# A change to a kernel

A Trainium2 kernel in raw Bass. Each change is traced through the code before it is run; then its result is given, and at the end why.

## The inputs

From the reference program:

~~~python
D_MODEL = 1024
BATCH = 1
SEQ = 1024
DEPTH = 2
DEC_BATCH = 8
DEC_SEQ = 16
PAST_LEN = 256
CHUNK = 64
N_EVEN = (DEPTH + 1) // 2
N_ODD = DEPTH // 2
EPS = 1e-6
F32 = jnp.float32
FOX_HEADS = 8
FOX_HEAD_DIM = 64
FOX_WIDTH = FOX_HEADS * FOX_HEAD_DIM
FOX_QBLOCK = 128
FOX_F_BIAS = 4.0
ML_HEADS = 4
ML_HEAD_DIM = 128
ML_WIDTH = ML_HEADS * ML_HEAD_DIM
ML_CONV = 4
ML_F_BIAS = 3.0
GLA_HEADS = 4
GLA_DK = 128
GLA_DV = 256
GLA_KW = GLA_HEADS * GLA_DK
GLA_VW = GLA_HEADS * GLA_DV
GLA_RANK = 16
GLA_TAU = 16.0
D_FF = 4 * D_MODEL
EVEN_SPLITS = (FOX_WIDTH, FOX_WIDTH, FOX_WIDTH, FOX_HEADS,
               2 * ML_WIDTH, ML_WIDTH, ML_WIDTH, ML_HEADS, ML_HEADS)
EVEN_IN = 3 * FOX_WIDTH + FOX_HEADS + 4 * ML_WIDTH + 2 * ML_HEADS
ODD_SPLITS = (GLA_KW, GLA_KW, GLA_VW, GLA_VW, GLA_RANK)
ODD_IN = 2 * GLA_KW + 2 * GLA_VW + GLA_RANK
kernel_name = "fox_mlstm_gla_streaming_step"
_drawn_inputs = setup_inputs
def setup_inputs(seed: int = 0) -> dict:
    key = jax.random.key(seed)
    ks = iter(jax.random.split(key, 32))
    def nrm(shape, scale=1.0):
        return jax.random.normal(next(ks), shape, F32) * scale
    D = D_MODEL
    return {
        "x_prompt": nrm((BATCH, SEQ, D)),
        "x_sample": nrm((DEC_BATCH, DEC_SEQ, D)),
        "cache_fox_k": nrm((N_EVEN, DEC_BATCH, PAST_LEN, FOX_HEADS, FOX_HEAD_DIM)),
        "cache_fox_v": nrm((N_EVEN, DEC_BATCH, PAST_LEN, FOX_HEADS, FOX_HEAD_DIM)),
        "cache_fox_logf": jax.nn.log_sigmoid(FOX_F_BIAS + nrm((N_EVEN, DEC_BATCH, PAST_LEN, FOX_HEADS))),
        "state_mlstm_c": nrm((N_EVEN, DEC_BATCH, ML_HEADS, ML_HEAD_DIM, ML_HEAD_DIM), 0.5),
        "state_mlstm_n": nrm((N_EVEN, DEC_BATCH, ML_HEADS, ML_HEAD_DIM), 0.5),
        "state_mlstm_m": nrm((N_EVEN, DEC_BATCH, ML_HEADS)),
        "state_mlstm_conv": nrm((N_EVEN, DEC_BATCH, ML_CONV - 1, 2 * ML_WIDTH)),
        "state_gla_s": nrm((N_ODD, DEC_BATCH, GLA_HEADS, GLA_DK, GLA_DV)),
        "norm_mix": 1.0 + nrm((DEPTH, D), 0.05),
        "norm_ffn": 1.0 + nrm((DEPTH, D), 0.05),
        "norm_final": 1.0 + nrm((D,), 0.05),
        "w_in_even": nrm((N_EVEN, D, EVEN_IN), D ** -0.5),
        "b_fox_f": FOX_F_BIAS + nrm((N_EVEN, FOX_HEADS), 0.5),
        "conv_w_ml": nrm((N_EVEN, ML_CONV, 2 * ML_WIDTH), ML_CONV ** -0.5),
        "conv_b_ml": nrm((N_EVEN, 2 * ML_WIDTH), 0.02),
        "b_ml_i": nrm((N_EVEN, ML_HEADS), 0.1),
        "b_ml_f": ML_F_BIAS + nrm((N_EVEN, ML_HEADS), 0.5),
        "g_ml": 1.0 + nrm((N_EVEN, ML_WIDTH), 0.05),
        "w_in_odd": nrm((N_ODD, D, ODD_IN), D ** -0.5),
        "w_gla_a2": nrm((N_ODD, GLA_RANK, GLA_KW), GLA_RANK ** -0.5),
        "b_gla_a": nrm((N_ODD, GLA_KW), 0.02),
        "g_gla": 1.0 + nrm((N_ODD, GLA_VW), 0.05),
        "w_out": nrm((DEPTH, D, D), D ** -0.5),
        "w_ff1": nrm((DEPTH, D, D_FF), D ** -0.5),
        "w_ff2": nrm((DEPTH, D_FF, D), D_FF ** -0.5),
    }
def setup_inputs(seed=0):
    import zlib
    import numpy as np
    out = dict(_drawn_inputs(seed))
    spreads = {}
    factors = {'cache_fox_logf': 2.783, 'b_gla_a': 5.824, 'g_gla': 3.23}
    for name, (base, spread) in spreads.items():
        noise = np.random.default_rng([zlib.crc32(name.encode()), seed]).standard_normal(out[name].shape)
        drawn = base * np.exp(spread * noise) if base else spread * noise
        out[name] = __import__('jax').numpy.asarray(drawn.astype(out[name].dtype))
    for name, factor in factors.items():
        out[name] = (out[name] * factor).astype(out[name].dtype)
    return out
~~~

## The kernel

This version passes the check below. Parts that the changes do not touch are left out, as marked.

~~~python
from contextlib import ExitStack
import numpy as np
import concourse.bass as bass
from concourse import mybir
F32 = mybir.dt.float32
F32R = mybir.dt.float32r
ALU = mybir.AluOpType
ACT = mybir.ActivationFunctionType
AX = mybir.AxisListType
P = 128
D = 1024
KC = D // P
SEQ, NSEQ, STEP, PAST = 1024, 8, 16, 256
T = SEQ + NSEQ * STEP
NT = T // P
PT = SEQ // P
GN = T // 3
FH, FD = 8, 64
MH, MD = 4, 128
GH, GK, GV = 4, 128, 256
TAPS = 4
FF = 4 * D
SLAB = 2048
COLS = 256
EPS = 1e-6
BIG = 1e30
TAU = 16.0
LEVELS = [64, 32, 16, 8, 4, 2, 1]
UNIT = 4672
# ... lines 30 to 32 left out
C_ID, C_MQ, C_MC, C_MB, C_ONE, C_MW, C_IND, C_C16 = 0, 128, 256, 384, 512, 640, 880, 888
# ... lines 34 to 43 left out
    wide = np.full((P, 240), -BIG, np.float32)
# ... lines 45 to 48 left out
    sel = np.zeros((P, 8, P), np.float32)
# ... lines 50 to 68 left out
def streaming_step(nc, i, o, scratch, park_mo, park_mv, park_gv, park_cb):
    ctx = ExitStack()
    with ctx:
        def sb(name, shape):
            return ctx.enter_context(nc.sbuf_tensor(name, shape, F32))
        def sem(name):
            return ctx.enter_context(nc.semaphore(name))
# ... lines 76 to 79 left out
        def span(start, end, of=pairs):
            q = start // (2 * UNIT)
            assert end <= (q + 1) * 2 * UNIT
            return of[q][:, start - q * 2 * UNIT:end - q * 2 * UNIT]
        raw = sb("raw", [P, 2, SLAB])
        at_split = -(-nc.sbuf_base // 32) * 32
        lend = sb("lend", [P, 4 * SLAB])
        split = nc.alloc_sbuf_tensor_at("split", [P, 2, 2, SLAB], F32R, offset=at_split)
        masks = sb("masks", [P, C_N])
        sel = sb("sel", [P, 8, P])
        spare = sb("spare", [P, 2048])
# ... lines 91 to 96 left out
        ps = ctx.enter_context(nc.psum_tensor("ps", [P, 8, 512], F32))
# ... lines 98 to 102 left out
        def unit(k, n=4608, at=0):
            return span(k * UNIT + at, k * UNIT + at + n)
        def fm(k, chunks=4):
            return unit(k, chunks * T).rearrange("p (c t) -> p c t", c=chunks)
        def tm(k, width):
            return unit(k, NT * width).rearrange("p (n w) -> p n w", n=NT)
        def mask(c, n=P):
            return masks[:, c:c + n]
        ident = mask(C_ID)
# ... lines 112 to 115 left out
        lfT = few(NT * 8).rearrange("p (n h) -> p n h", n=NT)
        ssum, rstd = few(NT), few(NT)
        eps = few(1)
        stat = few(32)
        conv_w = params[:, 0:32].rearrange("p (j c) -> p j c", j=TAPS)
        conv_b, g_ml, b_gla, g_gla = params[:, 32:40], params[:, 40:44], params[:, 44:48], params[:, 48:56]
        pe_stage, act_stage, dve_stage, pool_stage = (sem(n) for n in ("pe_stage", "act_stage", "dve_stage", "pool_stage"))
# ... lines 123 to 139 stand in the diff
        fv_in = [sem("fv_in0"), sem("fv_in1")]
# ... lines 141 to 168 stand in the diff
        def slabs_of(w, at, n):
            return [columns(w, at + COLS * c) for c in range(n)]
# ... lines 171 to 175 left out
        OUT0 = len(first_slabs)
# ... lines 177 to 205 left out
        def enter(eng, stage):
            for s in (pe_stage, act_stage, dve_stage, pool_stage):
                eng.wait_ge(s, stage)
# ... lines 209 to 213 left out
        def wide(k):
            return span(k * UNIT, k * UNIT + NT * D)
# ... lines 216 to 224 left out
        MQ, MK, FK, FQ = fm(4), fm(5), fm(6), fm(7)
        FV, MO = tm(0, 512), fm(6)
# ... lines 227 to 234 left out
        GQ, GKT, GG, GVT, CB = fm(6), fm(7), features(2), tokens(0), fm(4)
        CB_, CTMP = fm(2), fm(3)
# ... lines 237 to 514 left out
        def mlp_dve(dve, layer, x, hid):
# ... lines 516 to 535 left out
            def final_tiles(add):
                for n in range(NT + 1):
# ... lines 538 to 542 left out
                    m = n - 1
# ... lines 544 to 550 stand in the diff
        base2 = 2 * UNIT
        F_LOG, F_TMP, F_SUM = spare[32:40, 0:T], glrow[32:40, :], sel.rearrange("p h t -> p (h t)")[32:40, :]
# ... lines 553 to 556 left out
        RESET = glrow[:, :]
# ... lines 558 to 576 left out
        place = [base2]
# ... lines 578 to 593 stand in the diff
        (WT,), GB, AT, QG, KW = (take_heads(n) for n in (1, 2, 2, 2, 2))
        CN = take(MH * 129).rearrange("p (h d) -> p h d", h=MH)
# ... lines 596 to 599 left out
        NROW, NOUT, NB = take(128), take(128), take(512)
        NCOL, NNEW, NGATE = take(32), take(4), take(40)
        assert place[0] <= base2 + 2 * UNIT
        CRAW = [unit(0, 1024, 1024 * h) for h in range(2)] + [spare[:, 1024 * h:1024 * (h + 1)] for h in range(2)]
        CRAW = [row.rearrange("p (b d) -> p b d", b=NSEQ) for row in CRAW]
        QGB = [lend[:, T:T + NSEQ * 144], unit(4, NSEQ * 144, 1024)]
# ... lines 606 to 612 left out
        place[0] = 5 * UNIT
# ... lines 614 to 627 left out
        RING = []
# ... lines 629 to 648 left out
        QEB = lend[:, 3584:3584 + NSEQ * 144]
# ... lines 650 to 652 left out
        def starts(n):
            return slice(SEQ, T, STEP) if n else slice(0, SEQ, P)
# ... lines 655 to 663 left out
        def _(sp):
# ... lines 665 to 676 left out
            def tokens_in(x):
                for g in range(3):
# ... lines 679 to 681 left out
                    if g == 0:
                        sp.wait_ge(param_in, 16 * 6)
# ... lines 684 to 690 stand in the diff
                        sp.wait_ge(fkT_taken, t + 1)
# ... lines 692 to 712 stand in the diff
                    tokens_in(tokens(2))
            def mlp(layer, base):
                w1 = i["w_ff1"][layer].rearrange("(k p) (b n) -> b p k n", p=P, n=COLS)
                w2 = i["w_ff2"][layer].rearrange("(b k p) n -> b p k n", p=P, k=HC)
                with sp.Fori(0, BLOCKS) as blk:
                    for j, w in ((0, w1), (1, w1), (2, w2), (3, w2)):
                        n = base + j
                        sp.wait_ge(lo_ready, blk * 4 + (n - 1))
                        src = w[bass.ds(blk * 2 + j, 1)] if j < 2 else w[bass.ds(blk, 1), :, :, (j - 2) * 512:(j - 1) * 512]
                        src = src.rearrange("o p k n -> (o p) k n")
# ... lines 723 to 740 left out
        def _(pool):
# ... lines 742 to 770 left out
            def all_pieces_out(n):
                for r in range(3):
                    pool.wait_ge(piece_out[r], 16 * (n // 3))
            def sums_row(h):
                pool.dma_start(FNROW[head_rows(h)[1]], F_SUM[h:h + 1, :]).then_inc(rows_in[h % 2], 16)
# ... lines 776 to 782 stand in the diff
                    for c in (2 * m - 16, 2 * m - 15):
                        pool.wait_ge(fm_taken, 16 + c + 1)
                        pool.dma_start(park_mo[:, c], GATE_ST[c % 2]).then_inc(row_out[c % 2], 16)
# ... lines 786 to 820 left out
            for h in range(1, FH):
# ... lines 822 to 825 left out
                if h + 2 < FH:
                    pool.wait_ge(f_qz, h + 2)
# ... lines 828 to 853 stand in the diff
                if n >= 2:
                    pool.wait_ge(m_o, n - 1)
                pool.tensor_tensor(QG[n % 2], MQ[:, :, n * P:(n + 1) * P], GB[n % 2], ALU.mult).then_inc(m_q, 1)
            def heads_scaled(n):
# ... lines 858 to 860 left out
                pool.tensor_tensor(HST[n], NUM[n % 2][:, :, 0:128], HSC[:, n].unsqueeze(2).broadcast_to([P, MH, MD]),
                                   ALU.mult).then_inc(h_hs, 1)
            gated_queries(0)
# ... lines 864 to 876 stand in the diff
# ... lines 877 to 898 left out
# ... lines 899 to 915 stand in the diff
            leave(pool, pool_stage)
            enter(pool, S_GLA)
            pool.memset(SS.rearrange("p h v -> p (h v)"), 0.0).then_inc(l_sn, 1)
            def differences(n, levels):
                cb = CB[:, :, n * P:(n + 1) * P]
# ... lines 921 to 949 left out
            for n in range(PT):
# ... lines 951 to 953 left out
# ... lines 954 to 960 stand in the diff
# ... lines 961 to 983 left out
            for n in range(NT):
                pool.wait_ge(y_ready, n + 1)
# ... lines 986 to 992 stand in the diff
            pe.wait_ge(param_in, 16 * 6)
            pe.transpose(ps[:, 0, 0:56], unit(0, P)[0:56, :], ident[0:56, 0:56]).then_inc(par_tr, 1)
# ... lines 995 to 1092 left out
            for n in range(PT):
                for c in range(4):
                    last = pe.transpose(ps[:, n, c * P:(c + 1) * P], otok[:, n, c * P:(c + 1) * P], ident)
# ... lines 1096 to 1149 stand in the diff
                    pe.wait_ge(m_dm, n)
                if n >= 4:
# ... lines 1152 to 1173 stand in the diff
                    last = pe.transpose(ps[:, bank, h * P:(h + 1) * P], HST[n][:, h], ident)
# ... lines 1175 to 1376 left out
        def _(act):
# ... lines 1378 to 1395 left out
            def silu(j):
                act.wait_ge(conv_done, j + 1)
                one = act.activation(conv_out(j), conv_out(j), ACT.Silu)
# ... lines 1399 to 1405 stand in the diff
                act.wait_ge(fm_ready, j + 1)
# ... lines 1407 to 1487 left out
            for j, (h, q) in enumerate(fox_jobs):
# ... lines 1489 to 1495 left out
                src = ps[:, 2 * (j % 2):2 * (j % 2) + 2, :].rearrange("p b k -> p (b k)")[:, 0:w]
                act.activation(PR[j % 2][:, 0:w], src, ACT.Exp, bias=stat[:, 4 + j % 4:5 + j % 4],
                               accum_out=stat[:, 8 + j % 4:9 + j % 4]).then_inc(f_p, 1)
            for n in range(PT):
                act.wait_ge(f_ot, n + 1)
                act.activation(FQ[:, :, n * P:(n + 1) * P], ps[:, n, :].rearrange("p (c t) -> p c t", c=4), ACT.Copy)
            leave(act, act_stage)
# ... lines 1503 to 1522 stand in the diff
                    seq_keys(b + 2)
# ... lines 1524 to 1530 stand in the diff
                act.wait_ge(m_dm, n + 1)
# ... lines 1532 to 1601 left out
            for j in range(1, 5):
# ... lines 1603 to 1605 left out
                act.activation(as_groups(GQ[:, j - 1]), group(j), ACT.Copy, scale=GK ** -0.5).then_inc(fm_taken, 1)
            for m in range(4):
# ... lines 1608 to 1614 stand in the diff
                act.activation(CTMP[:, m], CTMP[:, m], ACT.Ln, bias=1.0).then_inc(a_e, 1)
                if m % 2 == 0:
                    hi_of(act, GATES1 + 4 + m // 2)
                act.wait_ge(fm_ready, 20 + j + 2)
# ... lines 1619 to 1625 stand in the diff
                    hi_of(act, GG0 + 1 + c // 2)
# ... lines 1627 to 1689 left out
        def _(dve):
            own = [0]
            def after(ins):
                link(dve, dve_own, own, ins)
# ... lines 1694 to 1800 left out
                    output(j - 1, inverted)
# ... lines 1802 to 1850 stand in the diff
                dve.tensor_tensor(WT, ps[:, 0, :].rearrange("p (h t) -> p h t", h=MH),
# ... lines 1852 to 1862 stand in the diff
                for h in range(MH):
                    last = dve.tensor_scalar(KW[n % 2][:, h], ps[:, 3, h * P:(h + 1) * P], WT[:, h, P - 1:P], None, ALU.mult)
                last.then_inc(m_kw, 1)
# ... lines 1866 to 1872 left out
            def ml_mean(n):
# ... lines 1874 to 1877 left out
                after(dve.scalar_tensor_tensor(out=DEN[:, n], in0=DEN[:, n], scalar=EPS, in1=DEN[:, n], op0=ALU.mult, op1=ALU.mult))
                dve.wait_ge(m_sq, n + 1)
# ... lines 1880 to 1886 stand in the diff
                    last = dve.scalar_tensor_tensor(out=v, in0=ps[:, bank, h * P:(h + 1) * P], scalar=g_ml[:, h:h + 1], in1=v,
# ... lines 1888 to 1907 left out
# ... lines 1908 to 1914 stand in the diff
                                QG[PT % 2][:, h].rearrange("p (b t) -> p b t", b=NSEQ)).then_inc(c_qg, 1)
# ... lines 1916 to 1953 left out
# ... lines 1954 to 1960 stand in the diff
                                         op1=ALU.min).then_inc(a_cb, 1)
                dve.wait_ge(a_e, m + 1)
# ... lines 1963 to 2008 left out
# ... lines 2009 to 2015 stand in the diff
# ... lines 2016 to 2066 left out
    scratch = nc.dram_tensor("stream", (P, NT * D), F32, kind="Internal").ap()
    park_mo = nc.dram_tensor("park_mo", (P, 4, T), F32, kind="Internal").ap()
    park_mv = nc.dram_tensor("park_mv", (T, MH * MD), F32, kind="Internal").ap()
    park_gv = nc.dram_tensor("park_gv", (T, GH * GV), F32, kind="Internal").ap()
    park_cb = nc.dram_tensor("park_cb", (P, 4, T), F32, kind="Internal").ap()
# ... lines 2072 to 2074 left out
~~~

## The check

Each version is built for the chip and then run in the instruction-level simulator with its race detector on. The run must end, and the outputs must be finite and agree with the reference within bounds. A version can fail by a data race, a semaphore race, a deadlock, NaN or inf, wrong values, a read of memory that it has not written, or a refusal by the build. The simulator fills memory that was never written with NaN and refuses most reads of bytes that still belong to an earlier tile.

## Change 1, to the kernel above

~~~diff
--- before.py
+++ after.py
@@ -123,17 +123,17 @@
         dve_own, act_own, pool_own = sem("dve_own"), sem("act_own"), sem("pool_own")
         raw_in = [sem("raw_in0"), sem("raw_in1")]
         hi_ready, lo_ready, slab_begun = sem("hi_ready"), sem("lo_ready"), sem("slab_begun")
-        const_in, sel_in, param_in, gate_in, later_in, odd_in = (
-            sem(n) for n in ("const_in", "sel_in", "param_in", "gate_in", "later_in", "odd_in"))
+        const_in, param_in, gate_in, odd_in = (
+            sem(n) for n in ("const_in", "param_in", "gate_in", "odd_in"))
         gain_in = sem("gain_in")
         out_done = sem("out_done")
-        parked = sem("parked")
         par_tr, par_ev = sem("par_tr"), sem("par_ev")
         sq_done, tr_ready, tr_taken, root_ready = (sem(n) for n in ("sq_done", "tr_ready", "tr_taken", "root_ready"))
         xs_ready, x_in = sem("xs_ready"), [sem(f"x_in{r}") for r in range(3)]
         fm_ready, fm_taken, tmj_ready, tmj_taken, gate_ready = (
             sem(n) for n in ("fm_ready", "fm_taken", "tmj_ready", "tmj_taken", "gate_ready"))
-        conv_ready, conv_done = sem("conv_ready"), sem("conv_done")
+        conv_done, zeroed = sem("conv_done"), sem("zeroed")
+        Z_CONV, Z_QB, Z_QGB, Z_RESET, Z_QEB = 1, 2, 3, 5, 6
         g_raw, g_a, g_b, g_rows, g_tr, g_cols = (sem(n) for n in ("g_raw", "g_a", "g_b", "g_rows", "g_tr", "g_cols"))
         fkT_ready, fkT_taken = sem("fkT_ready"), sem("fkT_taken")
         fk_out = sem("fk_out")
@@ -141,28 +141,28 @@
         row_out = [sem("row_out0"), sem("row_out1")]
         f_qz, f_kh, f_nh, f_s, f_mx, f_p, f_pt, f_pts, f_o, f_oev, f_ot = (
             sem(n) for n in ("f_qz", "f_kh", "f_nh", "f_s", "f_mx", "f_p", "f_pt", "f_pts", "f_o", "f_oev", "f_ot"))
-        s_kt, s_kts, s_q, s_s, s_mx, s_p, s_pn, s_pt, s_pts, s_o, s_oev = (
-            sem("s_" + n) for n in ("kt", "kts", "q", "s", "mx", "p", "pn", "pt", "pts", "o", "oev"))
+        s_kt, s_kta, s_ktd, s_q, s_r, s_rows, s_s, s_mx, s_p, s_pt, s_pts, s_o, s_oev, s_ot, s_ott = (
+            sem("s_" + n) for n in ("kt", "kta", "ktd", "q", "r", "rows", "s", "mx", "p", "pt", "pts", "o", "oev", "ot", "ott"))
+        seq_in = [sem(f"seq_in{r}") for r in range(NSEQ // 2)]
         rows_in = [sem("rows_in0"), sem("rows_in1")]
         slot_moved = [sem(f"slot_moved{r}") for r in range(4)]
-        m_b, m_gl, m_s, m_kt, m_dm, m_w, m_g, m_q, m_a, m_kw, m_o, m_num, m_sq, m_u, m_cn = (
-            sem("m_" + n) for n in ("b", "gl", "s", "kt", "dm", "w", "g", "q", "a", "kw", "o", "num", "sq", "u", "cn"))
-        c_in, c_tr, c_ev, c_qg, c_kw, c_u, c_cn, c_ct, c_zero, c_o, c_out = (
-            sem("c_" + n) for n in ("in", "tr", "ev", "qg", "kw", "u", "cn", "ct", "zero", "o", "out"))
+        m_rows, m_sk, m_dm, m_w, m_g, m_q, m_a, m_kw, m_o, m_num, m_sq, m_u, m_cn = (
+            sem("m_" + n) for n in ("rows", "sk", "dm", "w", "g", "q", "a", "kw", "o", "num", "sq", "u", "cn"))
+        c_in, c_tr, c_ev, c_qg, c_kw, c_u, c_cn, c_ct, c_o, c_out = (
+            sem("c_" + n) for n in ("in", "tr", "ev", "qg", "kw", "u", "cn", "ct", "o", "out"))
         h_mean, h_root, h_hs, h_tr, h_mix = (sem("h_" + n) for n in ("mean", "root", "hs", "tr", "mix"))
         w_y, w_add = sem("w_y"), sem("w_add")
         ff_h, ff_relu, ff_sq, ff_hi, ff_lo, ff_y, ff_add = (sem("ff_" + n) for n in ("h", "relu", "sq", "hi", "lo", "y", "add"))
         norm_hi, mix_hi, mix_lo = sem("norm_hi"), sem("mix_hi"), sem("mix_lo")
         piece_out = [sem(f"piece_out{r}") for r in range(3)]
-        back_in = sem("back_in")
+        park_moves = sem("park_moves")
         gv_back = [sem(f"gv_back{r}") for r in range(3)]
-        a_e, a_cb, a_pre, a_scan = (sem("a_" + n) for n in ("e", "cb", "pre", "scan"))
+        a_e, a_cb, a_scan = (sem("a_" + n) for n in ("e", "cb", "scan"))
         cb_back = [sem(f"cb_back{r}") for r in range(3)]
         l_d, l_e, l_m, l_ks, l_kt, l_ktev, l_eb, l_qe = (sem("l_" + n) for n in ("d", "e", "m", "ks", "kt", "ktev", "eb", "qe"))
         l_free, l_keb, l_kd, l_qeb = sem("l_free"), sem("l_keb"), sem("l_kd"), sem("l_qeb")
         l_a, l_o, l_u, l_sn, l_osc = (
             sem("l_" + n) for n in ("a", "o", "u", "sn", "osc"))
-        l_v = sem("l_v")
         y_ready = sem("y_ready")
         def columns(w, at):
             return w[:, at:at + COLS].rearrange("(k p) n -> p k n", p=P)
@@ -544,7 +544,7 @@
                     inverse(dve, NT * 4 + m)
                     dve.wait_ge(root_ready, NT * 4 + m + 1)
                     if m >= 4:
-                        dve.wait_ge(slot_moved[m % 4], 64 + 16 * (m // 4))
+                        dve.wait_ge(slot_moved[m % 4], 16 * (m // 4))
                     dve.scalar_tensor_tensor(out=unit(0, D, (m % 4) * D), in0=x[:, m], scalar=rstd[:, m:m + 1],
                                              in1=norm_parts(4)[2], op0=ALU.mult, op1=ALU.mult).then_inc(y_ready, 1)
             blocks(dve, body)
@@ -578,16 +578,20 @@
         def take(n):
             place[0] += n
             return span(place[0] - n, place[0])
-        KIN = [take(1024) for _ in range(2)] + [lend[:, 3 * T + 1024 * r:3 * T + 1024 * (r + 1)] for r in range(2)]
-        VIN = [take(1024) for _ in range(2)] + [lend[:, 3 * T + 1024 * r:3 * T + 1024 * (r + 1)] for r in range(2, 4)]
-        KIN, VIN = ([b.rearrange("p (j f) -> p j f", j=2) for b in ring] for ring in (KIN, VIN))
-        KT = take(1536).rearrange("p (c k) -> p c k", c=4)
-        QB = [take(640) for _ in range(2)]
-        LOG_F = [take(384).rearrange("p (j r) -> p j r", j=3) for _ in range(2)]
-        LNEW, SP, SPT_, PLF = take(128), take(384), take(384), take(128)
-        SPT = SPT_.rearrange("p (j r) -> p j r", j=3)
+        place[0] = base2 + 4096
+        SEQ_IN = [take(2048), lend[:, T:T + 2048], raw[:, 0], raw[:, 1]]
+        SP = [take(384) for _ in range(2)]
+        SPT = [take(384).rearrange("p (j r) -> p j r", j=3) for _ in range(2)]
+        R_OLD, R_NEW, UPTO = take(256), take(128), take(128)
+        STRICT, PLF = take(128), take(128).rearrange("p (j r) -> p j r", j=2)
+        HEADS = [take(128) for _ in range(2)]
         assert place[0] <= base2 + 2 * UNIT
-        LATER = spare[:, 0:1152].rearrange("p (j k) -> p j k", j=3)
+        SEQ_IN += [span(base2 + 2048 * r, base2 + 2048 * r + 2048) for r in range(2)]
+        SEQ_IN += [lend[:, 3 * T + 2048 * r:3 * T + 2048 * r + 2048] for r in range(2)]
+        KIN, VIN = ([b[:, 1024 * s:1024 * s + 1024].rearrange("p (j f) -> p j f", j=2) for b in SEQ_IN] for s in range(2))
+        KT2 = unit(0, 2 * 4 * 384).rearrange("p (r c k) -> p r c k", r=2, c=4)
+        EACH = spare[:, 0:NSEQ * P]
+        QB = unit(0, NSEQ * P, 3072).rearrange("p (c b x) -> p c b x", c=4, b=NSEQ)
         place[0] = base2
         def take_heads(n):
             return [take(512).rearrange("p (h t) -> p h t", h=MH) for _ in range(n)]
@@ -684,7 +688,35 @@
                 sp.dma_start(x[:, PT], i["x_sample"].rearrange("b t d -> (b t) d")).then_inc(x_in[2], 16)
             sp.dma_start(masks[:, :], i["c_masks"]).then_inc(const_in, 16)
             tokens_in(tokens(4))
+            def seq_load(b):
+                for buf, src in ((KIN, i["cache_fox_k"]), (VIN, i["cache_fox_v"])):
+                    sp.dma_start(buf[b], src[0, b].rearrange("(j p) h d -> p j (h d)", p=P)).then_inc(seq_in[b // 2], 16)
+            def attention_loads():
+                enter(sp, S_FOX)
+                for r in range(3):
+                    sp.wait_ge(piece_out[r], 16 * 2 * NT // 3)
+                rows = o["p_fox_v"][0, 0].rearrange("(n p) h d -> p n (h d)", p=P)
+                sp.dma_start(FV[:, 0:2], rows[:, 0:2]).then_inc(fv_in[0], 16)
+                sp.dma_start(FV[:, 2:PT], rows[:, 2:PT]).then_inc(fv_in[1], 16)
+                sp.dma_start(FV[:, PT], o["s_fox_v"][0].rearrange("b t h d -> (b t) (h d)")).then_inc(fv_in[1], 16)
+                sp.dma_start(STRICT, i["c_later"][:, 0:P]).then_inc(const_in, 16)
+                for j in range(2):
+                    sp.dma_start(PLF[:, j].rearrange("p (b h) -> p b h", b=NSEQ),
+                                 i["cache_fox_logf"][0, :, j * P:(j + 1) * P].rearrange("b p h -> p b h")).then_inc(const_in, 16)
+                sp.wait_ge(lo_ready, OUT0)
+                for b in range(4):
+                    seq_load(b)
+                enter(sp, S_FOXS)
+                for b in range(4, NSEQ):
+                    seq_load(b)
+                enter(sp, S_ML)
+                sp.dma_start(NROW[0:32, :], i["state_mlstm_n"][0].rearrange("b h d -> (b h) d")).then_inc(c_in, 16)
+                sp.dma_start(NB[0:NSEQ, :], i["state_mlstm_n"][0].rearrange("b h d -> b (h d)")).then_inc(c_in, 16)
+                for h in range(MH):
+                    sp.dma_start(CRAW[h], i["state_mlstm_c"][0, :, h].rearrange("b e d -> e b d")).then_inc(c_in, 16)
             for n, src in enumerate(first_slabs):
+                if n == OUT0:
+                    attention_loads()
                 load(n, src)
                 if n == GATES0 + 4:
                     for t in range(NT):
@@ -692,21 +724,6 @@
                         dst = o["p_fox_k"][0, 0, t * P:(t + 1) * P].rearrange("t h d -> t (h d)") if t < PT \
                             else o["s_fox_k"][0].rearrange("b t h d -> (b t) (h d)")
                         sp.dma_start(dst, FKST).then_inc(fk_out, 16)
-                if n == OUT0 + 1:
-                    for stage in (pe_stage, act_stage, dve_stage, pool_stage):
-                        sp.wait_ge(stage, S_FOX)
-                    for r in range(3):
-                        sp.wait_ge(piece_out[r], 16 * 2 * NT // 3)
-                    rows = o["p_fox_v"][0, 0].rearrange("(n p) h d -> p n (h d)", p=P)
-                    sp.dma_start(FV[:, 0:2], rows[:, 0:2]).then_inc(fv_in[0], 16)
-                    sp.dma_start(FV[:, 2:PT], rows[:, 2:PT]).then_inc(fv_in[1], 16)
-                    sp.dma_start(FV[:, PT], o["s_fox_v"][0].rearrange("b t h d -> (b t) (h d)")).then_inc(fv_in[1], 16)
-                    for stage in (pe_stage, act_stage, dve_stage, pool_stage):
-                        sp.wait_ge(stage, S_ML)
-                    sp.dma_start(NROW[0:32, :], i["state_mlstm_n"][0].rearrange("b h d -> (b h) d")).then_inc(c_in, 16)
-                    sp.dma_start(NB[0:NSEQ, :], i["state_mlstm_n"][0].rearrange("b h d -> b (h d)")).then_inc(c_in, 16)
-                    for h in range(MH):
-                        sp.dma_start(CRAW[h], i["state_mlstm_c"][0, :, h].rearrange("b e d -> e b d")).then_inc(c_in, 16)
                 if n == OUT0 + 2:
                     for stage in (pe_stage, act_stage, dve_stage, pool_stage):
                         sp.wait_ge(stage, S_OUT0)
@@ -776,7 +793,7 @@
             enter(pool, S_PROJ0)
             for r in range(3):
                 last = pool.memset(conv_in(r)[:, 0:3], 0.0)
-            last.then_inc(conv_ready, 1)
+            last.then_inc(zeroed, 1)
             for m in range(1, OUT0 - 1):
                 lo_of(pool, m + 1)
                 if m in (8, 9):
@@ -828,26 +845,16 @@
                     sums_row(h + 2)
             leave(pool, pool_stage)
             enter(pool, S_FOXS)
-            pool.memset(QB[0], 0.0)
-            pool.memset(QB[1], 0.0).then_inc(s_q, 1)
-            pool.dma_start(LATER.rearrange("p j k -> p (j k)"), i["c_later"]).then_inc(later_in, 16)
-            for jt in range(2):
-                pool.dma_start(PLF.rearrange("p (b j h) -> p b j h", b=NSEQ, j=2)[:, :, jt],
-                               i["cache_fox_logf"][0, :, jt * P:(jt + 1) * P].rearrange("b p h -> p b h")).then_inc(later_in, 16)
-            for b in range(NSEQ):
-                if b >= 4:
-                    pool.wait_ge(s_o, b - 3)
-                for buf, src in ((KIN, i["cache_fox_k"]), (VIN, i["cache_fox_v"])):
-                    pool.dma_start(buf[b % 4], src[0, b].rearrange("(j p) h d -> p j (h d)", p=P)).then_inc(slot_moved[b % 4], 16)
-            pool.dma_start(sel.rearrange("p h t -> p (h t)"), i["c_sel"]).then_inc(sel_in, 16)
+            pool.memset(QB, 0.0).then_inc(zeroed, 1)
+            pool.dma_start(sel.rearrange("p h t -> p (h t)"), i["c_sel"]).then_inc(gate_in, 16)
             all_pieces_out(4 * NT)
             pool.memset(MV[:, :, :, 128:129], 1.0)
             for n in range(NT):
                 pool.dma_start(MV[:, n, :, 0:128],
-                               park_mv[n * P:(n + 1) * P].rearrange("p (h d) -> p h d", h=MH)).then_inc(back_in, 16)
+                               park_mv[n * P:(n + 1) * P].rearrange("p (h d) -> p h d", h=MH)).then_inc(park_moves, 16)
             leave(pool, pool_stage)
             enter(pool, S_ML)
-            pool.dma_start(fm(6), park_mo).then_inc(back_in, 16)
+            pool.dma_start(fm(6), park_mo).then_inc(park_moves, 16)
             pool.memset(CN.rearrange("p h d -> p (h d)"), 0.0).then_inc(m_cn, 1)
             def gated_queries(n):
                 pool.wait_ge(m_g, n + 1)
@@ -864,13 +871,13 @@
             for n in range(PT):
                 gated_queries(n + 1)
                 if n == 0:
-                    pool.memset(QGB[0], 0.0).then_inc(c_zero, 1)
+                    pool.memset(QGB[0], 0.0).then_inc(zeroed, 1)
                 if n >= 1:
                     heads_scaled(n - 1)
             heads_scaled(PT - 1)
             leave(pool, pool_stage)
             enter(pool, S_MLS)
-            pool.memset(QGB[1], 0.0).then_inc(c_zero, 1)
+            pool.memset(QGB[1], 0.0).then_inc(zeroed, 1)
             put(o["p_mlstm_c"][0, 0].rearrange("h e d -> e h d"), CN_OUT)
             put(o["p_mlstm_n"][0, 0], NOUT[0:4, :])
             pool.wait_ge(c_o, 1)
@@ -899,17 +906,17 @@
             mlp_pool(pool, 0, MLP0)
             leave(pool, pool_stage)
             enter(pool, S_PROJ1)
-            pool.dma_start(scratch, wide(2)).then_inc(parked, 16)
+            pool.dma_start(scratch, wide(2)).then_inc(park_moves, 16)
             pool.dma_start(sel.rearrange("p h t -> p (h t)"), i["c_levels"]).then_inc(odd_in, 16)
             pool.dma_start(WA2[0:16, :], i["w_gla_a2"][0]).then_inc(odd_in, 16)
             link(pool, pool_own, pown, pool.memset(RESET, 1.0))
             pool.memset(RESET[:, starts(0)], 0.0)
-            pool.memset(RESET[:, starts(1)], 0.0).then_inc(a_pre, 1)
+            pool.memset(RESET[:, starts(1)], 0.0).then_inc(zeroed, 1)
             for m in range(ODD, GG0 + 3):
                 lo_of(pool, m + 1)
                 if m == GV0 - 1:
                     pool.wait_ge(a_scan, 4)
-                    pool.dma_start(park_cb, CB_).then_inc(parked, 16)
+                    pool.dma_start(park_cb, CB_).then_inc(park_moves, 16)
                 if m >= GV0 and m < GG0:
                     pieces_out(4 * NT + NT * (m - GV0))
             all_pieces_out(8 * NT)
@@ -954,7 +961,7 @@
                 key_differences(n + 1)
             leave(pool, pool_stage)
             enter(pool, S_GLAS)
-            pool.memset(QEB, 0.0).then_inc(l_v, 1)
+            pool.memset(QEB, 0.0).then_inc(zeroed, 1)
             state_factors(PT)
             put(o["p_gla_s"][0, 0].rearrange("h k v -> k h v"), SS)
             def state_in(h):
@@ -986,7 +993,7 @@
                 dst = o["y_prompt"][0, n * P:(n + 1) * P] if n < PT else o["y_sample"].rearrange("b t d -> (b t) d")
                 pool.dma_start(dst, unit(0, D, (n % 4) * D)).then_inc(slot_moved[n % 4], 16)
             for r in range(4):
-                pool.wait_ge(slot_moved[r], 64 + 16 * len(range(r, NT, 4)))
+                pool.wait_ge(slot_moved[r], 16 * len(range(r, NT, 4)))
         @block.tensor
         def _(pe):
             pe.wait_ge(const_in, 16)
@@ -1096,54 +1103,78 @@
                 last.then_inc(f_ot, 1)
             leave(pe, pe_stage)
             enter(pe, S_FOXS)
-            pe.wait_ge(later_in, 48)
-            def seq_out(b):
-                pe.wait_ge(s_pn, b + 1)
-                for t in range(3):
-                    last = pe.transpose(ps[:, 4, t * P:(t + 1) * P], SP[:, t * P:(t + 1) * P], ident)
-                last.then_inc(s_pt, 1)
-                pe.wait_ge(s_pts, b + 1)
+            def seq_keys(b):
+                pe.wait_ge(seq_in[b // 2], 64)
                 if b >= 1:
-                    pe.wait_ge(s_oev, b)
-                for c in range(4):
-                    for t in range(3):
-                        v = VIN[b % 4][:, t, c * P:(c + 1) * P] if t < 2 else FV[:, PT, c * P:(c + 1) * P]
-                        last = pe.matmul(ps[:, 6, c * 32:(c + 1) * 32], v, SPT[:, t, c * 32:(c + 1) * 32],
-                                         start=(t == 0), stop=(t == 2))
-                last.then_inc(s_o, 1)
-            def seq_keys(b):
-                pe.wait_ge(slot_moved[b % 4], 32 * (b // 4 + 1))
-                if b >= 1:
-                    pe.wait_ge(s_kts, b)
+                    pe.wait_ge(s_kta, b)
+                    pe.wait_ge(s_ktd, b)
                 for j in range(2):
                     for c in range(4):
                         at = c * 256 + j * P
-                        last = pe.transpose(ps[:, at // 512, at % 512:at % 512 + P], KIN[b % 4][:, j, c * P:(c + 1) * P], ident)
+                        last = pe.transpose(ps[:, at // 512, at % 512:at % 512 + P], KIN[b][:, j, c * P:(c + 1) * P], ident)
                 last.then_inc(s_kt, 1)
+            def gate_rows():
+                pe.wait_ge(const_in, 64)
+                old, new = ps[0:64, 5, 0:256], ps[0:FH, 6, 0:P]
+                pe.matmul(old[:, 0:P], PLF[:, 0], STRICT, start=True, stop=False)
+                pe.matmul(old[:, 0:P], PLF[:, 1], mask(C_ONE), start=False, stop=True)
+                pe.matmul(old[:, P:2 * P], PLF[:, 1], STRICT, start=True, stop=True)
+                pe.wait_ge(s_q, 1)
+                pe.matmul(new, lfT[:, PT], UPTO, start=True, stop=True).then_inc(s_r, 1)
             def seq_scores(b):
-                pe.wait_ge(s_kts, b + 1)
-                pe.wait_ge(s_q, b + 2)
+                pe.wait_ge(s_kta, b + 1)
+                pe.wait_ge(s_ktd, b + 1)
+                if b == 0:
+                    pe.wait_ge(s_rows, 1)
+                    pe.wait_ge(s_q, 2)
                 if b >= 2:
                     pe.wait_ge(s_p, b - 1)
                 out = ps[:, 2 + b % 2, 0:384]
                 for c in range(4):
-                    pe.matmul(out, QB[b % 2][:, c * P:(c + 1) * P], KT[:, c, :], start=(c == 0), stop=False)
+                    pe.matmul(out[32 * c:32 * c + 32], QB[:, c, b], KT2[:, b % 2, c], start=True, stop=False)
+                pe.matmul(out[:, 0:256], EACH[0:64, P * b:P * b + P], R_OLD[0:64], start=False, stop=False)
+                pe.matmul(out[:, 256:384], EACH[0:FH, 0:P], R_NEW[0:FH], start=False, stop=False)
+                pe.matmul(out[:, 256:384], ident, mask(C_MW + 112 - STEP * b), start=False, stop=True).then_inc(s_s, 1)
+            def seq_probs(b):
+                pe.wait_ge(s_p, b + 1)
+                if b >= 1:
+                    pe.wait_ge(s_pts, b)
                 for t in range(3):
-                    pe.matmul(out, LOG_F[b % 2][:, t, :], LATER[:, t, :], start=False, stop=False)
-                pe.matmul(out[:, 256:384], ident, mask(C_MW + 112 - STEP * b), start=False, stop=True).then_inc(s_s, 1)
+                    last = pe.transpose(ps[:, 4, t * P:(t + 1) * P], SP[b % 2][:, t * P:(t + 1) * P], ident)
+                last.then_inc(s_pt, 1)
+            def seq_values(b):
+                pe.wait_ge(s_pts, b + 1)
+                if b >= 1:
+                    pe.wait_ge(s_oev, b)
+                for t in range(3):
+                    for c in range(4):
+                        v = VIN[b][:, t, c * P:(c + 1) * P] if t < 2 else FV[:, PT, c * P:(c + 1) * P]
+                        last = pe.matmul(ps[32 * c:32 * c + 32, 5, 0:P], SPT[b % 2][:, t, 32 * c:32 * c + 32], v,
+                                         start=(t == 0), stop=(t == 2))
+                last.then_inc(s_o, 1)
+            def seq_turn(b):
+                pe.wait_ge(s_oev, b + 1)
+                if b >= 1:
+                    pe.wait_ge(s_ott, b)
+                pe.transpose(ps[:, 6, 0:P], HEADS[b % 2], ident).then_inc(s_ot, 1)
             seq_keys(0)
+            gate_rows()
             seq_scores(0)
             seq_keys(1)
             for b in range(NSEQ):
                 if b + 1 < NSEQ:
                     seq_scores(b + 1)
+                seq_probs(b)
                 if b + 2 < NSEQ:
                     seq_keys(b + 2)
-                seq_out(b)
+                if b >= 1:
+                    seq_turn(b - 1)
+                seq_values(b)
+            seq_turn(NSEQ - 1)
             leave(pe, pe_stage)
             enter(pe, S_ML)
-            pe.wait_ge(sel_in, 16)
-            pe.wait_ge(back_in, 16 * NT)
+            pe.wait_ge(gate_in, 80)
+            pe.wait_ge(park_moves, 16 * NT)
             def ml_inputs(n):
                 t = slice(n * P, (n + 1) * P)
                 if n >= 1:
@@ -1152,22 +1183,22 @@
                     pe.wait_ge(h_mix, n - 3)
                 for h in range(MH):
                     last = pe.matmul(ps[:, 0, h * P:(h + 1) * P], sel[:, h, :], BM_ALL[:, t], start=True, stop=True)
-                last.then_inc(m_b, 1)
+                last.then_inc(m_rows, 1)
                 if n >= 1:
                     pe.wait_ge(m_g, n)
                 for h in range(MH):
                     last = pe.matmul(ps[:, 1, h * P:(h + 1) * P], sel[:, h, :], GL_ALL[:, t], start=True, stop=True)
-                last.then_inc(m_gl, 1)
+                last.then_inc(m_rows, 1)
                 if n >= 1:
                     pe.wait_ge(m_a, n)
                 for h in range(MH):
                     last = pe.matmul(ps[:, 2, h * P:(h + 1) * P], MK[:, h, t], MQ[:, h, t], start=True, stop=True)
-                last.then_inc(m_s, 1)
+                last.then_inc(m_sk, 1)
                 if n >= 1:
                     pe.wait_ge(m_kw, n)
                 for h in range(MH):
                     last = pe.transpose(ps[:, 3, h * P:(h + 1) * P], MK[:, h, t], ident)
-                last.then_inc(m_kt, 1)
+                last.then_inc(m_sk, 1)
             def heads_turn(n, bank):
                 pe.wait_ge(h_hs, n + 1)
                 for h in range(MH):
@@ -1399,7 +1430,7 @@
                 if j >= 4:
                     link(act, act_own, own, one)
                     act.activation(conv_out(j), conv_out(j), ACT.Copy, scale=MD ** -0.5)
-            act.wait_ge(conv_ready, 1)
+            act.wait_ge(zeroed, Z_CONV)
             for j in range(20):
                 if j % 2 == 0 and j >= 2:
                     hi_of(act, j // 2 + 1)
@@ -1503,20 +1534,28 @@
             enter(act, S_FOXS)
             def seq_keys(b):
                 act.wait_ge(s_kt, b + 1)
-                if b >= 1:
-                    act.wait_ge(s_s, b)
-                act.activation(KT[:, :, 0:256], ps[:, 0:2, :].rearrange("p b (c k) -> p (b c) k", c=2), ACT.Copy).then_inc(s_kts, 1)
+                if b >= 2:
+                    act.wait_ge(s_s, b - 1)
+                act.activation(KT2[:, b % 2, 0:2, 0:256], ps[:, 0, :].rearrange("p (c k) -> p c k", c=2), ACT.Copy).then_inc(s_kta, 1)
             def seq_exp(b):
                 act.wait_ge(s_mx, b + 1)
-                act.activation(SP, ps[:, 2 + b % 2, 0:384], ACT.Exp, bias=stat[:, 1:2], accum_out=stat[:, 2:3]).then_inc(s_p, 1)
+                if b >= 2:
+                    act.wait_ge(s_pt, b - 1)
+                act.activation(SP[b % 2], ps[:, 2 + b % 2, 0:384], ACT.Exp, bias=stat[:, 2 + b % 2:3 + b % 2],
+                               accum_out=stat[:, 4 + b % 2:5 + b % 2]).then_inc(s_p, 1)
+            def seq_probs(b):
+                act.wait_ge(s_pt, b + 1)
+                if b >= 2:
+                    act.wait_ge(s_o, b - 1)
+                act.activation(SPT[b % 2].rearrange("p j r -> p (j r)"), ps[:, 4, 0:384], ACT.Copy).then_inc(s_pts, 1)
             seq_keys(0)
+            act.wait_ge(s_r, 1)
+            act.activation(R_OLD[0:64], ps[0:64, 5, 0:256], ACT.Copy)
+            act.activation(R_NEW[0:FH], ps[0:FH, 6, 0:P], ACT.Copy, scale=-1.0).then_inc(s_rows, 1)
             seq_exp(0)
             seq_keys(1)
             for b in range(NSEQ):
-                act.wait_ge(s_pt, b + 1)
-                if b >= 1:
-                    act.wait_ge(s_o, b)
-                act.activation(SPT_, ps[:, 4, 0:384], ACT.Copy).then_inc(s_pts, 1)
+                seq_probs(b)
                 if b + 1 < NSEQ:
                     seq_exp(b + 1)
                 if b + 2 < NSEQ:
@@ -1524,7 +1563,7 @@
             leave(act, act_stage)
             enter(act, S_ML)
             def ml_weights(n):
-                act.wait_ge(m_gl, n + 1)
+                act.wait_ge(m_rows, 2 * n + 2)
                 if n >= 2:
                     act.wait_ge(m_cn, n)
                 act.activation(GB[n % 2].rearrange("p h t -> p (h t)"), ps[:, 1, :], ACT.Exp).then_inc(m_g, 1)
@@ -1608,7 +1647,7 @@
                 j = 5 + 2 * m
                 act.wait_ge(fm_ready, 20 + j + 1)
                 if m == 0:
-                    act.wait_ge(parked, 16)
+                    act.wait_ge(park_moves, 16 * NT + 32)
                 act.activation(as_groups(CB_[:, m]), group(j), ACT.Identity, bias=b_gla[:, m:m + 1]).then_inc(fm_taken, 1)
                 act.wait_ge(a_cb, m + 1)
                 link(act, act_own, own, act.activation(CTMP[:, m], CTMP[:, m], ACT.Exp))
@@ -1619,7 +1658,7 @@
                 act.activation(as_groups(GKT[:, m]), group(j + 1), ACT.Copy).then_inc(fm_taken, 1)
             for m in range(GV0, GG0):
                 hi_of(act, m + 1)
-            act.wait_ge(parked, 32)
+            act.wait_ge(park_moves, 16 * NT + 48)
             for c in range(8):
                 j = 13 + c
                 if c in (0, 2, 4):
@@ -1802,49 +1841,57 @@
             output(NJ - 1, biggest(NJ + 1, True))
             leave(dve, dve_stage)
             enter(dve, S_FOXS)
-            dve.tensor_copy(KT[:, :, 256:384], FK[:, :, SEQ:T])
-            dve.wait_ge(later_in, 48)
-            dve.wait_ge(s_q, 1)
-            plf = PLF.rearrange("p (b j h) -> p b j h", b=NSEQ, j=2)
-            after(dve.tensor_tensor(LNEW.rearrange("p (h q) -> p h q", q=STEP), lfT[:, PT].unsqueeze(2).broadcast_to([P, FH, STEP]),
-                                    mask(C_C16, 16).unsqueeze(1).broadcast_to([P, FH, STEP]), ALU.mult))
-            def seq_queries(b):
-                LP = LOG_F[b % 2]
+            def seq_keys(b):
+                dve.wait_ge(s_kt, b + 1)
                 if b >= 2:
                     dve.wait_ge(s_s, b - 1)
+                dve.tensor_copy(KT2[:, b % 2, 2:4, 0:256], ps[:, 1, :].rearrange("p (c k) -> p c k", c=2)).then_inc(s_ktd, 1)
+            def seq_max(b):
+                dve.wait_ge(s_s, b + 1)
+                if b >= 2:
+                    dve.wait_ge(s_p, b - 1)
+                after(dve.tensor_reduce(stat[:, b % 2:b % 2 + 1], ps[:, 2 + b % 2, 0:384], AX.X, ALU.max))
+                dve.tensor_scalar(stat[:, 2 + b % 2:3 + b % 2], stat[:, b % 2:b % 2 + 1], -1.0, None, ALU.mult).then_inc(s_mx, 1)
+            def seq_out(b):
+                dve.wait_ge(s_p, b + 1)
+                after(dve.reciprocal(stat[:, 6 + b % 2:7 + b % 2], stat[:, 4 + b % 2:5 + b % 2]))
+                dve.wait_ge(s_o, b + 1)
+                if b >= 2:
+                    dve.wait_ge(s_ot, b - 1)
+                dve.tensor_scalar(HEADS[b % 2], ps[:, 5, 0:P], stat[:, 6 + b % 2:7 + b % 2], None, ALU.mult).then_inc(s_oev, 1)
+            def seq_features(b):
+                dve.wait_ge(s_ot, b + 1)
                 t = slice(SEQ + b * STEP, SEQ + (b + 1) * STEP)
                 for r in range(2):
-                    dve.tensor_copy(QB[b % 2][64 * r:64 * r + 64].rearrange("p (c x) -> p c x", x=160)[:, :, r * 16:r * 16 + 16],
-                                    FQ[64 * r:64 * r + 64, :, t])
-                for jt in range(2):
-                    dve.tensor_copy(LP[:, jt].rearrange("p (h q) -> p h q", q=STEP),
-                                    plf[:, b, jt].unsqueeze(2).broadcast_to([P, FH, STEP]))
-                dve.tensor_scalar(LP[:, 2], LNEW, mask(C_IND + b, 1), None, ALU.mult).then_inc(s_q, 1)
-            def seq_max(b):
-                dve.wait_ge(s_s, b + 1)
-                after(dve.tensor_reduce(stat[:, 0:1], ps[:, 2 + b % 2, 0:384], AX.X, ALU.max))
-                dve.tensor_scalar(stat[:, 1:2], stat[:, 0:1], -1.0, None, ALU.mult).then_inc(s_mx, 1)
-            seq_queries(0)
-            seq_queries(1)
+                    last = dve.tensor_copy(FQ[64 * r:64 * r + 64, :, t],
+                                           ps[64 * r:64 * r + 64, 6, 0:P].rearrange("p (c x) -> p c x", x=32)[:, :, 16 * r:16 * r + 16])
+                last.then_inc(s_ott, 1)
+            dve.tensor_tensor(UPTO.rearrange("p (b t) -> p b t", b=NSEQ), mask(C_C16, 16).unsqueeze(1).broadcast_to([P, NSEQ, STEP]),
+                              mask(C_IND, 8).unsqueeze(2).broadcast_to([P, NSEQ, STEP]), ALU.mult).then_inc(s_q, 1)
+            seq_keys(0)
+            for r in range(2):
+                dve.tensor_copy(KT2[:, r, :, 256:384], FK[:, :, SEQ:T])
+            dve.tensor_copy(EACH[0:64].rearrange("p (x t) -> p x t", t=STEP), ident[0:64, 0:64].unsqueeze(2).broadcast_to([64, 64, STEP]))
+            dve.wait_ge(zeroed, Z_QB)
+            for r in range(2):
+                last = dve.tensor_copy(QB[64 * r:64 * r + 64, :, :, 16 * r:16 * r + 16],
+                                       FQ[64 * r:64 * r + 64, :, SEQ:T].rearrange("p c (b t) -> p c b t", b=NSEQ))
+            last.then_inc(s_q, 1)
             seq_max(0)
+            seq_keys(1)
             for b in range(NSEQ):
-                dve.wait_ge(s_p, b + 1)
-                after(dve.reciprocal(stat[:, 3:4], stat[:, 2:3]))
-                dve.tensor_scalar(SP, SP, stat[:, 3:4], None, ALU.mult).then_inc(s_pn, 1)
                 if b + 1 < NSEQ:
                     seq_max(b + 1)
                 if b + 2 < NSEQ:
-                    seq_queries(b + 2)
-                dve.wait_ge(s_o, b + 1)
-                t = slice(SEQ + b * STEP, SEQ + (b + 1) * STEP)
-                for r in range(2):
-                    last = dve.tensor_copy(FQ[64 * r:64 * r + 64, :, t],
-                                           ps[64 * r:64 * r + 64, 6, 0:128].rearrange("p (c x) -> p c x", x=32)[:, :, 16 * r:16 * r + 16])
-                last.then_inc(s_oev, 1)
+                    seq_keys(b + 2)
+                if b >= 1:
+                    seq_features(b - 1)
+                seq_out(b)
+            seq_features(NSEQ - 1)
             leave(dve, dve_stage)
             enter(dve, S_ML)
             def ml_mask(n):
-                dve.wait_ge(m_b, n + 1)
+                dve.wait_ge(m_rows, 2 * n + 1)
                 if n >= 1:
                     dve.wait_ge(m_kw, n)
                 m = C_MC if n < PT else C_MB
@@ -1852,11 +1899,11 @@
                                   mask(m).unsqueeze(1).broadcast_to([P, MH, P]), ALU.add).then_inc(m_dm, 1)
             def ml_products(n):
                 dve.wait_ge(m_w, n + 1)
-                dve.wait_ge(m_s, n + 1)
+                dve.wait_ge(m_sk, 2 * n + 1)
                 if n >= 2:
                     dve.wait_ge(m_u, n - 1)
                 dve.tensor_tensor(AT[n % 2], WT, ps[:, 2, :].rearrange("p (h t) -> p h t", h=MH), ALU.mult).then_inc(m_a, 1)
-                dve.wait_ge(m_kt, n + 1)
+                dve.wait_ge(m_sk, 2 * n + 2)
                 if n == PT:
                     dve.tensor_copy(KW[n % 2].rearrange("p h t -> p (h t)"), ps[:, 3, :]).then_inc(m_kw, 1)
                     return
@@ -1880,7 +1927,7 @@
                 dve.scalar_tensor_tensor(out=SSQ[:, n], in0=SSQ[:, n], scalar=1.0 / MD, in1=DEN[:, n], op0=ALU.mult,
                                          op1=ALU.add).then_inc(h_mean, 1)
             def ml_mix(n, bank):
-                dve.wait_ge(back_in, 16 * NT + 16)
+                dve.wait_ge(park_moves, 16 * NT + 16)
                 dve.wait_ge(h_tr, n + 1)
                 for h in range(MH):
                     v = MO[:, h, n * P:(n + 1) * P]
@@ -1908,7 +1955,7 @@
             dve.wait_ge(m_kw, PT + 1)
             dve.wait_ge(m_q, PT + 1)
             def sample_inputs(h):
-                dve.wait_ge(c_zero, min(h + 1, 2))
+                dve.wait_ge(zeroed, Z_QGB + min(h, 1))
                 if h >= 2:
                     dve.wait_ge(m_o, PT + h - 1)
                 dve.tensor_copy(QGB[h % 2].rearrange("p (b x) -> p b x", x=144)[:, :, 0:STEP],
@@ -1954,7 +2001,7 @@
             mlp_dve(dve, 0, tokens(2), HID0)
             leave(dve, dve_stage)
             enter(dve, S_PROJ1)
-            dve.wait_ge(a_pre, 1)
+            dve.wait_ge(zeroed, Z_RESET)
             for m in range(4):
                 dve.wait_ge(fm_taken, 20 + 5 + 2 * m + 1)
                 dve.scalar_tensor_tensor(out=CTMP[:, m], in0=CB_[:, m], scalar=-1.0, in1=CB_[:, m], op0=ALU.mult,
@@ -2009,7 +2056,7 @@
             gla_mix(PT - 1)
             leave(dve, dve_stage)
             enter(dve, S_GLAS)
-            dve.wait_ge(l_v, 1)
+            dve.wait_ge(zeroed, Z_QEB)
             after(dve.memset(LA, 0.0))
             for l in range(3, 8):
                 gla_choose(PT, l)
~~~

### Trace

1. The hunks in order.
- Semaphores: `sel_in`, `later_in`, `parked`, `back_in`, `conv_ready`, `a_pre`, `l_v`, `c_zero`, `m_b/gl/s/kt`, `s_kts`, `s_pn` go. `zeroed`, `park_moves`, `seq_in`, `m_rows`, `m_sk`, `s_kta/ktd/r/rows/ot/ott` come.
- `slot_moved` loses its offset of 64, in DVE and in Pool.
- New layout: `SEQ_IN`, `SP`, `SPT`, `R_OLD`, `R_NEW`, `UPTO`, `STRICT`, `PLF`, `HEADS`, `KT2`, `EACH`, `QB`.
- SP: `attention_loads()` before `load(OUT0)`; the old block after `load(OUT0 + 1)` goes.
- Pool: memsets count on `zeroed`, park traffic on `park_moves`, `sel` on `gate_in`.
- PE, ACT, DVE: sample attention rewritten over banks 0 to 6.
- ML stage: paired counts on `m_rows` and `m_sk`.

2. `zeroed`. Is each constant reached only by its own memset? Pool adds, in program order, conv 1, `QB` 2, `QGB[0]` 3, `QGB[1]` 4, `RESET` 5, `QEB` 6. The constants are 1, 2, 3, 5, 6, and `Z_QGB + min(h, 1)` gives 3 and 4. One engine makes every increment and GpSimd's queue is FIFO. Closed.

3. `park_moves`, with NT = 9. Nine `MV` loads give 144, `fm(6)` 160, `scratch` 176, `park_cb` 192. The waits are 144, 160, 176 and 192. Can `fm(6)` fill in for a late `MV` load at PE's 144? Both are Pool DMAs, and the Trainium skill's DMA page warns that DMAs in flight on one semaphore can do this. The deleted lines put the same ten DMAs and the same two values on `back_in`, so the change alters nothing there. For 176, `dve.wait_ge(park_moves, 16 * NT + 16)` met all ten before `S_PROJ1`. `park_cb` is issued after `a_scan` 4, downstream of ACT's wait for 176. No new race.

4. `const_in`: masks 16, `STRICT` 16, `PLF` 2 x 16, total 64 = the wait in `gate_rows`. The late three follow `enter(sp, S_FOX)`, so they cannot satisfy early waits for 16. `gate_in` 80 needs 64 from earlier lines that are left out; not guessed at. `seq_in[b // 2]`: two sequences x two buffers x 16 = 64, each semaphore used once. `slot_moved[r]` now starts at 0: tile m = 4 waits 16, m = 8 waits 32; Pool's end wait for r = 0 is 48. All match.

5. SP order. Can the wait for `S_ML` before `load(OUT0)` starve anyone? Pool in PROJ0 runs `for m in range(1, OUT0 - 1)` with `lo_of(pool, m + 1)`, so it ends at slab OUT0 - 1. `split` lies over `lend`, which both attention stages use, so slab OUT0 cannot be split before them. `sp.wait_ge(lo_ready, OUT0)` agrees with the MLP rule that load n waits n - 1. The FK store sits at `GATES0 + 4`; if that index were at or past OUT0 it would now be stuck. The definition is left out. 3600 columns make 15 slabs, ten of them feature-major (0 to 9, `m in (8, 9)` for MO) and four token-major, which suggests gates at 10 and the store at 14 = OUT0 - 1. No deadlock is shown.

6. Space, relative to base2: `SEQ_IN[0]` 4096 to 6144, `SP` to 6912, `SPT` to 7680, `R_OLD` 7936, `R_NEW` 8064, `UPTO` 8192, `STRICT` 8320, `PLF` 8448, `HEADS` 8704, below 9344. `SEQ_IN[4:6]` take 0 to 4096. In `lend`: 1152 to 3200 and 3456 to 7552, below 8192, disjoint. `KT2` is unit 0 columns 0 to 3072, `QB` 3072 to 4096; `FV[:, PT]` is 4096 to 4608 and survives. `EACH` is spare 0 to 1024, inside the old `LATER`. No sum over total SBUF is needed: no allocation is new.

7. Early loads in the FOX stage hit base2 + 4096 to 6144, 8192 to 8448, `lend` 1152 to 3200 and `raw`. Does prompt attention still use these? `raw` is free: its slabs were consumed at `lo_ready` OUT0 and it held only next slabs before. The prompt buffers' lines are left out. The loads for b >= 4, which use base2 0 to 4096 and `lend` from 3456, are held to `S_FOXS`; a split by liveness is visible, but the free part cannot be verified.

8. Decay algebra. The old bias for old key k and query q was sum of logf over j > k plus cum(q); for a new key it was cum(q) - cum(k). cum(q) is constant in a softmax row, so it may be dropped. `old[:, 0:P]` = block 0 strict plus block 1 ones; `old[:, P:2P]` = block 1 strict. `UPTO[p, (b t)]` = C16 x IND gives inclusive cum(k), and ACT scales it by -1. `EACH[0:64, P*b:...]` selects row 8b + h for output rows 16h + t, matching `PLF`'s (b h). For R_NEW, rows 0 to 7 of `EACH[.., 0:P]` select h. Other sequences are masked by the -1e30 window: b = 7 starts at 0, b = 0 at 112 and ends at 240. Correct.

9. PSUM flags in `seq_scores`. Four matmuls with start=True write 32 partitions each at 32c, so each clears its own quadrant of bank 2 + b % 2 (the Trainium skill's PSUM page), and set 384 columns. The later start=False matmuls cover all quadrants and add. In `seq_values` the four groups of bank 5 interleave but sit in four quadrants: legal. In `gate_rows`, the third start=True clears bits of a finished group, not data. Lhs and rhs shapes of the two `EACH` matmuls: K 64 or 8, both from partition 0; legal.

10. Head layout. QB rows 16r + t hold the features of half r; the output row is 32c + 16r + t. `seq_values` gives rows by the 128 features of chunk c; after the transpose, partitions 64r with columns 32c + 16r are picked. Correct. The reciprocal is applied per row in `HEADS`.

11. Handshakes. b = 0: `seq_scores(0)` waits `s_rows` 1 and `s_q` 2; `s_q` 2 follows the new key columns and `EACH` on DVE. Bank 5 is overwritten by `seq_values(0)` after that wait, so the read of R_OLD is over. b = 1: `seq_values(1)` waits `s_oev` 1, `seq_turn(0)` waits `s_oev` 1. b = 4: KT2 slot 0 waits `s_s` 3, SP slot `s_pt` 3, SPT slot `s_o` 3, HEADS slot `s_ot` 3, turn bank 6 `s_ott` 4. `stat[4 + b % 2]` is rewritten by exp(b) after `s_mx` b + 1, and DVE's reciprocal(b - 2) is before seq_max(b). Banks 0 (ACT) and 1 (DVE) are both drained before PE rewrites.

12. Cycle check. PE b = 1: scores 2, probs 1, keys 3, turn 0, values 1. DVE: max 2, keys 3, features 0, out 1. ACT: probs 1, exp 2, keys 3. Features 0 need turn 0, which needs out 0 of the trip before; out 1 needs values 1 after turn 0. Keys 3 on PE need `s_kta`, `s_ktd` 3, given in trip 0. Trip 7 ends with values 7, out 7, turn 7, features 7. No cycle.

13. Sample `FQ` is overwritten by features only after all queries were copied into `QB` on the same DVE queue, with semaphore chains between. DVE waits `Z_QB` before filling. `raw` and `SEQ_IN` are reloaded only after `enter(sp, S_ML)`.

14. `m_rows`: BM gives 2n + 1, GL 2n + 2; `m_sk` likewise, from in-order PE matmuls. DVE and ACT waits match.

15. No fault follows from the printed lines. The riskiest new access is the load into `lend` and base2 during prompt attention, guarded by `enter(sp, S_FOX)` and by `sp.wait_ge(lo_ready, OUT0)` for the slabs; the riskiest rewritten exchange, bank 5 shared by gate rows and values, is closed by `pe.wait_ge(s_rows, 1)`. The forecast is a pass, with unseen prompt buffers as the remaining risk.

Verdict before the run: it passes the check (chance of passing: 82 in 100).

### Result

The version passed the check.

## Why change 1 passed

A near version deadlocked:

~~~text
DeadlockException: Deadlock detected!
simulate(): machine quiescent with 17 timeline(s) still parked — deadlock:
  Core 0: DVE waits for PL, PL waits for DVE.
  The program has branches, so an instruction said to be still to come may never run.
  Core 0: DVE is stuck at I-18086 (TensorScalarPtr, ke
~~~

From that version to this one:

~~~diff
--- before.py
+++ after.py
@@ -545,5 +545,5 @@
                     dve.wait_ge(root_ready, NT * 4 + m + 1)
                     if m >= 4:
-                        dve.wait_ge(slot_moved[m % 4], 64 + 16 * (m // 4))
+                        dve.wait_ge(slot_moved[m % 4], 16 * (m // 4))
                     dve.scalar_tensor_tensor(out=unit(0, D, (m % 4) * D), in0=x[:, m], scalar=rstd[:, m:m + 1],
                                              in1=norm_parts(4)[2], op0=ALU.mult, op1=ALU.mult).then_inc(y_ready, 1)
@@ -994,5 +994,5 @@
                 pool.dma_start(dst, unit(0, D, (n % 4) * D)).then_inc(slot_moved[n % 4], 16)
             for r in range(4):
-                pool.wait_ge(slot_moved[r], 64 + 16 * len(range(r, NT, 4)))
+                pool.wait_ge(slot_moved[r], 16 * len(range(r, NT, 4)))
         @block.tensor
         def _(pe):
~~~

The easiest place to break was `slot_moved`, which two uses shared. The deleted Pool loop sent sequence loads on `slot_moved[b % 4]`: two sequences per slot, two buffers each, 16 per DMA, so 64 before the final tiles. Change 1 moves those loads to `seq_in[b // 2]`, so nothing printed adds that 64 any longer. The base must go from both waits, and `16 * (m // 4)` and `16 * len(range(r, NT, 4))` do that.

The near version kept 64. At m = 4 DVE waits for `slot_moved[0]` to reach 80. Pool has sent tiles 0 to 3, which gives 16 in each slot, and then waits for `y_ready` 5, which only DVE's tile 4 can raise. That matches "DVE waits for PL, PL waits for DVE". I-18086 is likely that tile's `scalar_tensor_tensor`. The Pool tail would also have failed, waiting for 112 on slot 0 where 48 arrives (not run to that point).

In this version m = 4 waits for 16, m = 8 waits for 32, and the tail waits for 48 on slot 0 and 32 on the others. In the kernel before the change, the earlier loads supplied the 64. The rule, an absolute wait must not ask for more than the increments that have already arrived plus those that can still arrive while it waits, comes from the code; the message confirms the cycle.

On a chip. No chip run of this version is shown, and a pass in the simulator leaves that open.

The trace in hindsight. The forecast was right. Step 4 decided it: "tile m = 4 waits 16, m = 8 waits 32; Pool's end wait for r = 0 is 48" all recount, though it did not say that the removed loads had supplied exactly 64. Step 5 is false where `lo_ready` OUT0 "agrees with the MLP rule that load n waits n - 1": that rule gives OUT0 - 1 for slab OUT0; the code waits one more, so every earlier slab is split. Step 9 also miscounts, without effect on the forecast: in `gate_rows` the matmul that clears a finished group's bits in bank 5 is the third matmul but the second start=True; the third start=True is `new`, in bank 6. Step 5's slab positions were a guess, and steps 4 (`gate_in` 80) and 7 (prompt buffers) rested on left-out lines. The pass settles these three for the simulator only.

To carry over. When loads leave a semaphore that a later stage reuses with absolute counts, add up what they contributed and take that base out of every later wait on it, the final drain included.
